# A change to a kernel

A Trainium2 kernel in raw Bass. Each change is traced through the code before it is run; then its result is given, and at the end why.

## The inputs

From the reference program:

~~~python
D_MODEL = 1024
BATCH = 1
SEQ = 256
DEPTH = 2
HEAD_DIM = 64
N_HEADS_A = D_MODEL // (2 * HEAD_DIM)
N_HEADS_B = D_MODEL // (2 * HEAD_DIM)
N_HEADS_C = D_MODEL // (2 * HEAD_DIM)
A_WIDTH = N_HEADS_A * HEAD_DIM
B_WIDTH = N_HEADS_B * HEAD_DIM
HYB_IN = 3 * A_WIDTH + 3 * B_WIDTH + N_HEADS_B
DIFF_QK = 2 * N_HEADS_C * HEAD_DIM
DIFF_V = N_HEADS_C * 2 * HEAD_DIM
D_FF = 2816
CONV_WIDTH = 3
ROPE_THETA = 10000.0
DILATED_PATTERNS = ((128, 1), (512, 4), (2048, 16))
BLOCK_Q = 128
NORM_EPS = 1e-6
SUBLN_EPS = 1e-5
N_EVEN = (DEPTH + 1) // 2
N_ODD = DEPTH // 2
GRID_W = 64
CTX_LEN = 256
N_EVEN_2 = (DEPTH + 1) // 2
N_ODD_2 = DEPTH // 2
BLK = 128
A_HEADS = 4
A_DIM = 128
A_WIDTH_2 = A_HEADS * A_DIM
A_CHUNK = 64
B_HEADS = 8
B_KV = 2
B_WIN = 128
C_HEADS = 8
C_KV = 2
D_HEADS = 8
NA_ROWS = 8
NA_COLS = 16
MIX_WIDTH = A_WIDTH_2 + B_HEADS * HEAD_DIM
EPS = 1e-6
NEG = -1e30
EVEN_COLS = sum(EVEN_SPLITS)
ODD_COLS = sum(ODD_SPLITS)
f32 = jnp.float32
def setup_inputs(seed=0):
    out = dict(first_inputs(seed))
    for name, value in second_inputs(seed + 1).items():
        if name != "x":
            out[name + "_2"] = value
    return out
def setup_inputs(seed=0):
    import zlib
    import numpy as np
    out = dict(_drawn_inputs(seed))
    spreads = {}
    factors = {'final_norm': 2.917,
     'diff_subln': 4.789,
     'ffn_conv_b': 7.195,
     'norm_g_2': 8.0,
     'ffn_conv_b_2': 8.0,
     'mlstm_head_g_2': 22.856,
     'swa_qk_g_2': 8.0,
     'swa_sink_2': 8.0,
     'gqa_qk_g_2': 8.0,
     'na_qk_g_2': 8.0,
     'na_rpb_2': 21.46}
    for name, (base, spread) in spreads.items():
        noise = np.random.default_rng([zlib.crc32(name.encode()), seed]).standard_normal(out[name].shape)
        drawn = base * np.exp(spread * noise) if base else spread * noise
        out[name] = jnp.asarray(drawn.astype(out[name].dtype))
    for name, factor in factors.items():
        out[name] = (out[name] * factor).astype(out[name].dtype)
    return out
~~~

## The kernel

This version passes the check below. Parts that the changes do not touch are left out, as marked.

~~~python
import math
from contextlib import ExitStack
import numpy as np
import concourse.bass as bass
from concourse import mybir
ALU = mybir.AluOpType
ACT = mybir.ActivationFunctionType
F32 = mybir.dt.float32
F32R = mybir.dt.float32r
AX_X = mybir.AxisListType.X
P = 128
D = 1024
KT = D // P
DH = 64
NH = 8
FF = 2816
FC = FF // P
SEQ = 256
TT = 4
CTX, LAT, ALL = (0, 1), (2, 3), (0, 1, 2, 3)
MH, MD = 4, 128
SLOTS = 3
SLOT = 2048
HALF = SLOT // 2
HIGHS = 4
BIG_N = 4 * 2836
# ... lines 27 to 43 left out
    count = ((delta >= 0) & (delta <= 128)).astype(int) + ((delta >= 0) & (delta % 4 == 0)) + ((delta >= 0) & (delta % 16 == 0))
# ... lines 45 to 73 left out
        self.name, self.eng, self.sem, self.noted, self.n = name, eng, sem, noted, 0
    def one(self, step=None):
        self.n += 1
        if step is not None:
            self.note(step)
        return 1
    def note(self, step):
        self.noted[step] = self.n
def program(nc, io, out, known, noted, debug=None):
    with ExitStack() as ctx:
# ... lines 84 to 99 left out
        att_rows_a = sb("attention_rows", 2048, F32, nt_at + KT * 512)
        att_rows_b = sb("attention_turned", 2048, F32, nt_at)
        big_at = used[0]
        big = sb("big", BIG_N)
# ... lines 104 to 115 left out
        sink = sb("sink", NH)
# ... lines 117 to 120 left out
        mod = sb("mod", 3 * 512)
# ... lines 122 to 126 left out
        mxs = sb("mxs", 4 * 8)
# ... lines 128 to 135 left out
        psum = [ctx.enter_context(nc.psum_tensor(f"bank{i}", [P, 512], F32)) for i in range(8)]
        def sem(name):
            return ctx.enter_context(nc.semaphore(name))
        tensor_done, vector_done, scalar_done, gpsimd_done = sem("tensor_done"), sem("vector_done"), sem("scalar_done"), sem("gpsimd_done")
# ... lines 140 to 151 left out
        SEM = {"T": tensor_done, "V": vector_done, "A": scalar_done, "G": gpsimd_done}
        def done(*step):
            return known.get(step, 0)
# ... lines 155 to 158 left out
        ident = const("ident")
# ... lines 160 to 163 left out
        wslot = ring[:, :].rearrange("p (s n) -> p s n", s=SLOTS)
        wlow = ring_low[:, :].rearrange("p (s n) -> p s n", s=SLOTS)
        whigh = ring_high[:, :].rearrange("p (s n) -> p s n", s=HIGHS)
        def pick(n, row, rows=slice(0, P)):
# ... lines 168 to 205 left out
        EARLY_MOD = [(0, 0), (0, 1)]
        LATE_MOD = [(0, i) for i in range(2, 6)] + [(1, i) for i in (0, 1, 3, 2, 4, 5)]
        MOD_UNITS = 4
        ada_slot = [work[:, 0:SLOT], work[:, SLOT:2 * SLOT]]
        ada_stream, issue = [], []
        mod_view = lambda s: s.rearrange("p (a n) -> p a n", a=2)
        def mod_source(layer, idx, unit):
            return io["ada_w_2"][layer][unit * 2 * P:(unit + 1) * 2 * P, idx * D:(idx + 1) * D].rearrange("(a p) n -> p a n", p=P)
        def add_modulation(parts):
            first_slot["modulation"] = len(stream)
            for layer, idx in parts:
                for unit in range(MOD_UNITS):
# ... lines 218 to 225 stand in the diff
            begin(ph)
            if ada is not None:
                ada_stream.extend(mod_source(layer, idx, unit) for layer, idx in ada for unit in range(MOD_UNITS))
            for f in range(FC):
                src = w.rearrange("(k p) (u f c) -> p u k f c", p=P, u=2, c=P)[:, :, :, f, :]
# ... lines 231 to 274 left out
            i.then_inc(tensor_done, T.one(("T", "half", m)))
# ... lines 276 to 285 left out
                    A.eng.wait_ge(tensor_done, done("T", "half", m - HIGHS))
# ... lines 287 to 326 left out
                A.eng.activation(XN[j], xt[:, tiles[j], :], ACT.Copy, scale=stat[:, 24 + j:25 + j]).then_inc(scalar_done, A.one(("A", ph, "xn", j)))
# ... lines 328 to 330 left out
                V.eng.tensor_scalar(XN[j], xt[:, tiles[j], :], stat[:, 24 + j:25 + j], None, ALU.mult).then_inc(vector_done, V.one(("V", ph, "xn", j)))
# ... lines 332 to 338 left out
                        i.then_inc(tensor_done, T.one(("T", ph, "k", k)))
        TMP = [gate[:, 1024:1536], gate[:, 1536:2048]]
# ... lines 341 to 347 left out
        def turn_x_T(T, ph, x_ph, half, free=()):
# ... lines 349 to 354 left out
            i.then_inc(tensor_done, T.one(("T", ph, "turned", half)))
# ... lines 356 to 368 left out
            i.then_inc(tensor_done, T.one(("T", ph, "rstd")))
# ... lines 370 to 376 left out
                V.eng.scalar_tensor_tensor(out=stat[:, 16:18], in0=stat[:, 36:38], scalar=EPS, in1=g2[:, :, 0], op0=ALU.mult, op1=ALU.add).then_inc(vector_done, V.one(("V", ph, "first")))
            else:
                V.eng.wait_ge(scalar_done, done("A", x_ph, "squares", 1))
                V.eng.tensor_scalar(stat[:, 16:18], s2[:, :, 0], EPS, None, ALU.add).then_inc(vector_done, V.one(("V", ph, "first")))
            V.eng.wait_ge(scalar_done, done("A", ph, "root"))
            V.eng.reciprocal(stat[:, 24:26], stat[:, 24:26]).then_inc(vector_done, V.one(("V", ph, "inverse")))
            V.eng.wait_ge(tensor_done, done("T", ph, "rstd"))
# ... lines 384 to 396 left out
                        V.eng.tensor_tensor(nTl[:, q, span(LAT)], turned_k(q), high, ALU.subtract).then_inc(vector_done, V.one(("V", ph, "low", q)))
# ... lines 398 to 405 left out
                V.eng.tensor_scalar(xt[:, t, :], work[:, j * D:(j + 1) * D], stat[:, 40 + j:41 + j], None, ALU.mult).then_inc(vector_done, V.one(("V", ph, "final tokens")))
# ... lines 407 to 450 left out
            i.then_inc(tensor_done, T.one(("T", "context", "turned")))
        def context_V(V, which):
            V.eng.wait_ge(tensor_done, done("T", "context", "turned"))
# ... lines 454 to 456 left out
                    V.eng.tensor_scalar(context_k(k), context_k(k), a, b, ALU.mult, ALU.add).then_inc(vector_done, V.one(("V", "context", "features", k)))
# ... lines 458 to 460 left out
                    V.eng.tensor_tensor(nTl[:, q, span(CTX)], context_k(q), nTh[:, q, span(CTX)].bitcast(F32), ALU.subtract).then_inc(vector_done, V.one(("V", "context", "low", q)))
# ... lines 462 to 472 left out
            i.then_inc(tensor_done, T.one(("T", ph, "turned", k)))
# ... lines 474 to 484 left out
                V.eng.tensor_scalar(diag(j), ident, stat[:, 24 + j:25 + j], None, ALU.mult).then_inc(vector_done, V.one(("V", ph, "diag")))
# ... lines 486 to 489 left out
                    V.eng.tensor_scalar(wide_k(k)[:, SEQ:2 * SEQ], wide_k(k)[:, SEQ:2 * SEQ], a, b, ALU.mult, ALU.add).then_inc(vector_done, V.one(("V", ph, "features", k)))
# ... lines 491 to 493 left out
                    V.eng.tensor_tensor(nTl[:, q, :], wide_k(q), nTh[:, q, :].bitcast(F32), ALU.subtract).then_inc(vector_done, V.one(("V", ph, "low", q)))
# ... lines 495 to 502 left out
                    A.eng.wait_ge(tensor_done, done("T", ph, "turned", k))
# ... lines 504 to 514 left out
                    V.eng.wait_ge(tensor_done, done("T", ph, "k", k))
# ... lines 516 to 521 left out
                            V.eng.tensor_scalar(dst, src, a, None, ALU.mult).then_inc(vector_done, V.one(("V", ph, "features", k)))
                        else:
                            V.eng.tensor_scalar(dst, src, a, b, ALU.mult, ALU.add).then_inc(vector_done, V.one(("V", ph, "features", k)))
# ... lines 525 to 533 left out
                A.eng.activation(nTh[:, k, span(tiles)], TMP[k % 2][:, 0:len(tiles) * P], ACT.Copy).then_inc(scalar_done, A.one(("A", ph, "high", k)))
# ... lines 535 to 565 left out
                            i.then_inc(tensor_done, T.one(("T", ph, "piece", p["n"])))
# ... lines 567 to 570 left out
        def proj_T(T, ph, cuts, pieces, banks, between, normed=None, gates=None, first=0):
# ... lines 572 to 596 left out
                            i.then_inc(tensor_done, T.one(("T", ph, "piece", p["n"])))
# ... lines 598 to 607 left out
                    E.eng.wait_ge(tensor_done, done("T", ph, "piece", p["n"]))
# ... lines 609 to 612 left out
                        E.eng.tensor_copy(to, view(src)).then_inc(E.sem, E.one(("V", ph, "piece", p["n"])))
                    else:
                        E.eng.wait_ge(E.sem, E.n)
                        E.eng.activation(to, view(src), func).then_inc(E.sem, E.one(("A", ph, "piece", p["n"])))
# ... lines 617 to 622 left out
        def residual_V(V, ph, parts, gated, first=0, end=None):
# ... lines 624 to 630 left out
                V.eng.tensor_tensor(xt[:, t, a:b], xt[:, t, a:b], src, ALU.add).then_inc(vector_done, V.one(("V", ph, "x", n)))
# ... lines 632 to 682 left out
        def heads_rms_A(A, ph, n):
            A.eng.wait_ge(vector_done, done("V", ph, "inverse"))
            A.eng.wait_ge(scalar_done, A.n)
            A.eng.activation(rms[:, 0:n], rms[:, 0:n], ACT.Sqrt).then_inc(scalar_done, A.one(("A", ph, "rstd")))
# ... lines 687 to 703 left out
            i.then_inc(tensor_done, T.one(("T", ph, "turn", g)))
        def turns_T(T, ph, groups, banks=tuple(range(8)), needs=()):
            for g in range(len(groups)):
                turn_T(T, ph, groups, g, banks, needs if g == 0 else ())
        def turns_evac(E, ph, groups, which, banks=tuple(range(8))):
            for g in which:
                srcs, dst, scale = groups[g]
                if "VA"[g % 2] != E.name:
                    continue
                E.eng.wait_ge(tensor_done, done("T", ph, "turn", g))
                src = psum[banks[g % len(banks)]][:, 0:len(srcs) * P]
                if E.name == "V":
                    if scale == 1.0:
                        E.eng.wait_ge(E.sem, E.n)
                        E.eng.tensor_copy(dst, src).then_inc(E.sem, E.one(("V", ph, "turn", g)))
                    else:
                        E.eng.wait_ge(E.sem, E.n)
                        E.eng.tensor_scalar(dst, src, scale, None, ALU.mult).then_inc(E.sem, E.one(("V", ph, "turn", g)))
# ... lines 722 to 727 stand in the diff
                while units == 0 and at < turns:
                    next(steps)
                    at += 1
                for u in range(units):
                    next(dense)
                    while at * units < (u + 1) * turns:
# ... lines 734 to 737 left out
        def in_banks(pieces, banks):
            held = {}
# ... lines 740 to 744 left out
        def in_T(T, ph, cuts, pieces, normed, between={}):
# ... lines 746 to 757 left out
                                    i.then_inc(tensor_done, T.one(("T", ph, "piece", p["n"])))
# ... lines 759 to 839 left out
        def out_V(V, ph, tiles, banks, gated=False):
            for r in range(2):
                for c in range(2):
                    for q in range(2):
                        for j, t in enumerate(tiles):
                            n = len(tiles) * c + j
                            if r == 1 and q == 1:
                                V.eng.wait_ge(tensor_done, done("T", ph, "piece", n))
                                cols = xt[:, t, c * 512:c * 512 + 512]
                                if gated:
                                    at = t // 2 * D + c * 512
# ... lines 851 to 855 left out
        def out_A(A, ph, tiles, banks, gates=None):
            for r in range(2):
                if r == 1 and gates is not None:
                    gates(A)
                for c in range(2):
                    for q in range(2):
                        for j, t in enumerate(tiles):
                            n = len(tiles) * c + j
                            last = j == len(tiles) - 1
                            if r == 1 and q == 1:
                                if n == 0:
                                    A.eng.activation(stat[:, 32:33], const("ident", 0, 1), ACT.Sqrt).then_inc(scalar_done, A.one())
                                A.eng.wait_ge(vector_done, done("V", ph, "x", n))
                                A.eng.activation(psum[banks[n]][:, :], xt[:, t, c * 512:c * 512 + 512], ACT.Square, scale=D ** -0.5,
                                                 accum_out=stat[:, 2 * t + c:2 * t + c + 1]).then_inc(scalar_done, A.one(("A", ph, "squares", n)))
                            if last:
# ... lines 872 to 885 stand in the diff
            return 0 <= s < len(steps) and steps[s] is not None and "side" in steps[s]
        def buffer(way, s, x):
            return 2 * (s % (way["RT"] + 1)) + x
        def pair_T(T, ph, steps, way):
            RT, RP = way["RT"], way["RP"]
            turned, scored = [None], [None]
            def bank_free():
                if turned[0] is not None:
                    T.eng.wait_ge(SEM[turned[0][0]], done(*turned[0]))
            def turn(q, heads):
                n = steps[q]["n"]
                bank_free()
                T.eng.wait_ge(vector_done, done("V", ph, "probs", q))
                for x in heads:
                    for c in range(n // P):
                        at = (x * n if len(heads) == 2 else 0) + c * P
# ... lines 902 to 904 left out
            for s in range(len(steps) + RP):
# ... lines 906 to 940 left out
                if is_pair(steps, s - RP) and steps[s - RP]["tile"] != 0:
                    q = s - RP
                    j = steps[q]
                    T.eng.wait_ge(scalar_done, done("A", ph, "turned", q, 1))
                    for e, step in j["value_needs"]:
                        T.eng.wait_ge(SEM[e], done(*step))
                    if j["open"] and j["group"] >= 1:
                        T.eng.wait_ge(scalar_done, done("A", ph, "group", j["group"] - 1))
                        T.eng.wait_ge(vector_done, done("V", ph, "group", j["group"] - 1))
                    n = j["n"]
                    for c in range(n // P):
# ... lines 952 to 958 stand in the diff
                            l, r = (pt, head["v"][c]) if tok else (head["v"][c], pt)
                            i = T.eng.matmul(psum[way["sum_bank"]][rows_, cols], l, r, start=(first and c == 0), stop=(last and c == n // P - 1))
                    i.then_inc(tensor_done, T.one(("T", ph, "out", q)))
                    T.note(("T", ph, "sum", j["group"]))
                yield
        def pair_V(V, ph, steps, way, aside={}):
            RT, RP = way["RT"], way["RP"]
            for s in range(len(steps) + RP):
                if is_pair(steps, s):
                    j = steps[s]
                    if is_pair(steps, s - RT - 1):
                        V.eng.wait_ge(tensor_done, done("T", ph, "turn", s - RT - 1, 1))
                    for x, head in enumerate(j["heads"]):
                        b = buffer(way, s, x)
                        mn = mxs[:, b:b + 1]
                        bank = psum[way["scores"][x]][:, 0:j["n"]]
                        V.eng.wait_ge(tensor_done, done("T", ph, "scores", s, x))
                        if j["mask"] is not None:
                            V.eng.tensor_tensor_reduce(out=way["probs"](b, j["n"]), in0=bank, in1=j["mask"],
                                                       scale=1.0, scalar=(3e38 if head["sink"] is None else head["sink"]), op0=ALU.add, op1=ALU.min,
                                                       accum_out=mn).then_inc(vector_done, V.one(("V", ph, "read", s, x)))
# ... lines 980 to 995 left out
                if is_pair(steps, s):
# ... lines 997 to 1005 left out
                    for x, head in enumerate(j["heads"]):
                        pb = way["probs"](b + x, j["n"])
                        if head["factor"] is None:
                            V.eng.tensor_scalar(pb, pb, r[:, x:x + 1], None, ALU.mult).then_inc(vector_done, V.one())
                        else:
                            V.eng.tensor_scalar(pb, pb, r[:, x:x + 1], head["factor"], ALU.mult, ALU.mult).then_inc(vector_done, V.one())
                    V.note(("V", ph, "probs", s))
                if is_pair(steps, s - RP) and steps[s - RP]["close"] is not None and steps[s - RP]["close"][2] is not None:
                    j = steps[s - RP]
                    cols, high, low = j["close"]
                    V.eng.wait_ge(scalar_done, done("A", ph, "group", j["group"]))
                    V.eng.tensor_tensor(low, psum[way["sum_bank"]][:, cols], high.bitcast(F32), ALU.subtract).then_inc(vector_done, V.one(("V", ph, "group", j["group"])))
                yield
        def pair_A(A, ph, steps, way, aside={}):
            RT, RP = way["RT"], way["RP"]
            def turned(q, heads):
                n = steps[q]["n"]
                A.eng.wait_ge(tensor_done, done("T", ph, "turn", q, heads[-1]))
# ... lines 1024 to 1031 stand in the diff
                to = way["turned"](q)[:, heads[0] * n:(heads[-1] + 1) * n]
                A.eng.activation(to, psum[way["turn_bank"]][:, 0:len(heads) * n], ACT.Copy).then_inc(scalar_done, A.one(("A", ph, "turned", q, heads[-1])))
            for s in range(len(steps) + RP):
                if way["wide"] and is_pair(steps, s - RT):
                    turned(s - RT, (0, 1) if steps[s - RT]["n"] <= 256 else (0,))
                if is_pair(steps, s):
                    j = steps[s]
                    if j["mask"] is None and is_pair(steps, s - RT - 1):
                        A.eng.wait_ge(tensor_done, done("T", ph, "turn", s - RT - 1, 1))
                    for x, head in enumerate(j["heads"]):
                        b = buffer(way, s, x)
                        mn = mxs[:, b:b + 1]
                        A.eng.wait_ge(vector_done, done("V", ph, "max", s, x))
                        pb = way["probs"](b, j["n"])
                        A.eng.activation(pb, pb if j["mask"] is not None else psum[way["scores"][x]][:, 0:j["n"]], ACT.Exp, bias=mn, scale=-1.0,
                                         accum_out=mxs[:, 8 + b:9 + b]).then_inc(scalar_done, A.one(("A", ph, "read", s, x)))
# ... lines 1048 to 1290 left out
        def mod_unit_T(T, layer, unit, w, a, to):
            k = 2 * unit + a
            for j in range(4):
                i = T.eng.matmul(to[32 * j:32 * j + 32, :], silu_k[:, k, 2 - 2 * layer:34 - 2 * layer], w[:, a, j * MOD_N:(j + 1) * MOD_N],
                                 start=(k == 0), stop=(k == KT - 1))
            return i
# ... lines 1297 to 1304 left out
        def mod_rows_V(V, layer, idx, sums):
            if (layer, idx) == EARLY_MOD[0]:
                V.eng.wait_ge(adab_in, 16 * 8 * 2)
            V.eng.wait_ge(tensor_done, done("T", "mod sums", layer, idx))
            V.eng.wait_ge(vector_done, V.n)
            V.eng.tensor_tensor(mod_cols(idx), sums, mod_cols(idx), ALU.add).then_inc(vector_done, V.one(("V", "mod rows", layer, idx)))
        def mod_flat_T(T, layer, idx, to):
            T.eng.wait_ge(vector_done, done("V", "mod rows", layer, idx))
            picks = const("ident").rearrange("p (j r) -> p j r", r=32)[:, :, 2 * layer:2 * layer + 2]
            for half in range(2):
                i = T.eng.matmul(to[:, 8 * half:8 * half + 8], mod_cols(idx)[:, half * P:(half + 1) * P], picks, start=True, stop=True)
            i.then_inc(tensor_done, T.one(("T", "mod flat", layer, idx)))
        def mod_flat_V(V, layer, idx, of):
            V.eng.wait_ge(tensor_done, done("T", "mod flat", *((layer, idx) if (layer, idx) in LATE_MOD else EARLY_MOD[-1])))
            at = layer * 64 + FLAT[idx] * 16
            V.eng.tensor_copy(modcol[:, at:at + 16].rearrange("p (j h s) -> p h j s", j=4, h=2), of.rearrange("p (h j s) -> p h j s", h=2, j=4)).then_inc(vector_done, V.one(("V", "mod flat", layer, idx)))
            if idx in (1, 4):
                m = 0 if idx == 1 else 1
                g3 = veccol[:, 32 + layer * 16 + m * 8:32 + layer * 16 + m * 8 + 8].rearrange("p (k o) -> p k o", o=1).to_broadcast([P, KT, 2])
                V.eng.wait_ge(vector_done, V.n)
                V.eng.scalar_tensor_tensor(
                    out=acol[:, layer * 32 + m * 16:layer * 32 + (m + 1) * 16].rearrange("p (k s) -> p k s", s=2),
                    in0=modcol[:, at:at + 16].rearrange("p (k s) -> p k s", s=2),
                    scalar=1.0, in1=g3, op0=ALU.add, op1=ALU.mult).then_inc(vector_done, V.one(("V", "mod flat", layer, idx)))
            if (layer, idx) == (0, 1):
                tokens_a = acol[:, 0:16].rearrange("p (k s) -> p k s", s=2)[:, :, 1]
                V.eng.wait_ge(vector_done, V.n)
                V.eng.tensor_tensor(tokens_a, tokens_a, veccol[:, 80:88], ALU.mult).then_inc(vector_done, V.one(("V", "mod flat", layer, idx)))
        EARLY_FLAT = lambda g: psum[5][:, 16 * g:16 * g + 16]
        def early_flat_T(T):
            for g, (layer, idx) in enumerate(EARLY_MOD):
                mod_flat_T(T, layer, idx, EARLY_FLAT(g))
# ... lines 1337 to 1386 stand in the diff
                for j in range(4):
                    i = T.eng.matmul(psum[bank + 2 * streams.index(s) + j // 2][:, j % 2 * MOD_N:(j % 2 + 1) * MOD_N], pick(P, 32 * j + 2 * layer + s),
                                     mod_cols(idx), start=True, stop=True)
            i.then_inc(tensor_done, T.one(("T", ph, "gates")))
        def gates_A(A, ph, streams, up=None, bank=4):
            if up is not None:
                A.eng.wait_ge(vector_done, done("V", up, "low", FC - 1))
            A.eng.wait_ge(tensor_done, done("T", ph, "gates"))
            for s in streams:
                for half in range(2):
                    A.eng.wait_ge(scalar_done, A.n)
                    A.eng.activation(gate[:, s * D + half * 512:s * D + half * 512 + 512], psum[bank + 2 * streams.index(s) + half][:, :], ACT.Copy).then_inc(scalar_done, A.one(("A", ph, "gates")))
# ... lines 1399 to 1607 left out
        def mlstm_T(T, ph):
            def sums(g):
                h, d = g // 2, g % 2
                T.eng.wait_ge(vector_done, done("V", ph, "pt", 4 * h + 3))
                if g >= 1:
                    T.eng.wait_ge(vector_done, done("V", ph, "h", g - 1))
                for t in range(4):
                    srcs = [s for s in range(4) if t in REACH[d][s]]
                    for m, s in enumerate(srcs):
                        i = T.eng.matmul(psum[SUMS[t // 2]][:, (t % 2) * W:(t % 2 + 1) * W], PT(d, s)[:, t * P:(t + 1) * P],
                                         vals3(s)[:, h, :], start=(m == 0), stop=(m == len(srcs) - 1))
                i.then_inc(tensor_done, T.one(("T", ph, "sum", g)))
            def qk(n):
                h, s = n // 4, n % 4
                if n >= 1:
                    T.eng.wait_ge(vector_done, done("V", ph, "pt", n - 1))
                a = SEQ if s >= 2 else 0
                T.eng.matmul(psum[QK][:, a:512], f512(4 + h)[:, s * P:(s + 1) * P], f512(h)[:, a:512], start=True, stop=True).then_inc(tensor_done, T.one(("T", ph, "qk", n)))
            T.eng.wait_ge(vector_done, done("V", "2.0 turn", "turn", 6))
            T.eng.wait_ge(scalar_done, done("A", "2.0 turn", "turn", 7))
            yield
            for h in range(MH + 1):
                if h >= 1:
                    sums(2 * h - 2)
                yield
                if h >= 1:
                    sums(2 * h - 1)
                if h < MH:
                    qk(4 * h)
                yield
                for s in range(1, 4 if h < MH else 1):
                    qk(4 * h + s)
                    yield
# ... lines 1641 to 1662 left out
        def mlstm_V(V, ph):
            def finish(g):
                h, d = g // 2, g % 2
                V.eng.wait_ge(tensor_done, done("T", ph, "sum", g))
                banks = [psum[SUMS[i]][:, 0:2 * W].rearrange("p (t e) -> p t e", e=W) for i in range(2)]
                r = st2[:, 0:4]
                for i in range(2):
                    V.eng.tensor_copy(st2[:, 4 + 2 * i:6 + 2 * i], banks[i][:, :, MD]).then_inc(vector_done, V.one())
                V.eng.wait_ge(vector_done, V.n)
                V.eng.scalar_tensor_tensor(out=r, in0=st2[:, 4:8], scalar=-1.0, in1=st2[:, 4:8], op0=ALU.mult, op1=ALU.max).then_inc(vector_done, V.one())
                e = mcol[:, d * 32 + 16:d * 32 + 32].rearrange("p (t h) -> p t h", h=MH)[:, :, h]
                V.eng.wait_ge(vector_done, V.n)
                V.eng.tensor_tensor(r, r, e, ALU.max).then_inc(vector_done, V.one())
                V.eng.wait_ge(vector_done, V.n)
                V.eng.reciprocal(r, r).then_inc(vector_done, V.one())
                hh = big[:, :].rearrange("p (t e) -> p t e", e=S3)[:, :, h * P:(h + 1) * P]
                rb = r.rearrange("p (t o) -> p t o", o=1).to_broadcast([P, 4, P])
                to = hh if d == 0 else final_g[:, 512:1024].rearrange("p (t e) -> p t e", e=P)
                for i in range(2):
                    V.eng.wait_ge(vector_done, V.n)
                    V.eng.tensor_tensor(to[:, 2 * i:2 * i + 2, :], banks[i][:, :, 0:MD], rb[:, 2 * i:2 * i + 2, :], ALU.mult).then_inc(vector_done, V.one())
                V.note(("V", ph, "h", g))
                if d == 1:
                    V.eng.wait_ge(vector_done, V.n)
                    V.eng.tensor_tensor(hh, hh, to, ALU.add).then_inc(vector_done, V.one())
            yield
            for h in range(MH + 1):
                if h >= 1:
                    finish(2 * h - 2)
                yield
                for s in range(4 if h < MH else 0):
                    n = 4 * h + s
                    V.eng.wait_ge(tensor_done, done("T", ph, "qk", n))
                    if h >= 1 and s == 0:
                        V.eng.wait_ge(tensor_done, done("T", ph, "sum", 2 * h - 1))
                    for d in range(2):
                        V.eng.wait_ge(scalar_done, done("A", ph, "w", 8 * h + 2 * s + d))
                        for a, b in runs(REACH[d][s]):
                            V.eng.tensor_tensor(PT(d, s)[:, a:b], psum[QK][:, a:b], WT(2 * s + d)[:, a:b], ALU.mult).then_inc(vector_done, V.one())
                    V.note(("V", ph, "pt", n))
                    if h >= 1 and s == 2:
                        finish(2 * h - 1)
                    yield
            finish(2 * MH - 1)
            V.note(("V", ph, "done"))
            yield
# ... lines 1709 to 2158 left out
        js, jl = tile_pairs(jobs_e(0)), tile_pairs(jobs_e(1))
        for j in jl:
            j["group"] += 4
        turns_m = turns_mout()
        out_done = [("G", ("G", "mo", "out", t)) for t in ALL]
        MOUT_AT = (10, 11, 12, 13)
        ATTN, ML = "2.0 attention", "ml"
# ... lines 2166 to 2181 stand in the diff
            next(attention)
            next(modulation, None)
            next(attention)
            for u in range(1 + 5 * MH + 2):
                if modulation_first:
                    next(modulation, None)
                next(recurrent)
                if not modulation_first:
                    next(modulation, None)
                if u % 5 != 4:
                    next(attention)
            for _ in recurrent:
                pass
            for _ in attention:
                next(modulation, None)
            for _ in modulation:
                pass
# ... lines 2199 to 2353 left out
        def _(pool):
            G = Progress("G", pool, gpsimd_done, noted)
# ... lines 2356 to 2390 left out
~~~

## The check

Each version is built for the chip and then run in the instruction-level simulator with its race detector on. The run must end, and the outputs must be finite and agree with the reference within bounds. A version can fail by a data race, a semaphore race, a deadlock, NaN or inf, wrong values, a read of memory that it has not written, or a refusal by the build. The simulator fills memory that was never written with NaN and refuses most reads of bytes that still belong to an earlier tile.

## Change 1, to the kernel above

~~~diff
--- before.py
+++ after.py
@@ -218,8 +218,8 @@
                     n = len(stream) - first_slot["modulation"]
                     if n == 0:
                         issue.append(("rows out", None))
-                    if n in (1, 2):
-                        issue.extend(("rows in", h) for h in (2 * n - 2, 2 * n - 1))
+                    if n in (1, 3):
+                        issue.extend(("rows in", h) for h in (n - 1, n))
                     stream.append((mod_source(layer, idx, unit), mod_view))
                     issue.append(("weights", len(stream) - 1))
         def add_up(ph, w, ada=None):
@@ -722,6 +722,130 @@
                 else:
                     E.eng.wait_ge(E.sem, E.n)
                     E.eng.activation(dst, src, ACT.Copy, scale=scale).then_inc(E.sem, E.one(("A", ph, "turn", g)))
+        chunks = lambda a: a.rearrange("p (c q) -> p c q", q=SEQ)
+        SCORED, TURNED, SUMMED = (3, 4), 0, 7
+        old_queries = lambda x: big[:, :].rearrange("p (t e) -> p t e", e=S3)[:, :, 2064 + MH + SEQ * x:2064 + MH + SEQ * (x + 1)]
+        rows_of = lambda s, x, n: att_rows_a[:, 512 * (2 * (s % 2) + x):512 * (2 * (s % 2) + x) + n]
+        def joined(group, n, x):
+            b = x if n > 256 else 0
+            part = chunks(att_rows_b[:, 1024 * b:1024 * b + 1024]) if group % 2 == 0 else old_queries(b)
+            return part if n > 256 else part[:, 2 * x:2 * x + 2, :]
+        def heads_of(n):
+            return ((0,), (1,)) if n > 256 else ((0, 1),)
+        def att_T(T, ph, steps):
+            count, held = len(steps), None
+            for s in range(count + 3):
+                if s < count:
+                    j = steps[s]
+                    if s >= 1:
+                        e = "V" if steps[s - 1]["mask"] is not None else "A"
+                        T.eng.wait_ge(SEM[e], done(e, ph, "read", s - 1, 1))
+                    for (a, b, terms), (_, _, others) in zip(j["heads"][0]["scores"], j["heads"][1]["scores"]):
+                        for m in range(len(terms)):
+                            for x, (l, r) in enumerate((terms[m], others[m])):
+                                i = T.eng.matmul(psum[SCORED[x]][:, a:b], l, r, start=(m == 0), stop=(m == len(terms) - 1))
+                                if m == len(terms) - 1 and b == j["n"]:
+                                    i.then_inc(tensor_done, T.one(("T", ph, "scores", s, x)))
+                yield
+                if 0 <= s - 1 < count:
+                    q = s - 1
+                    n = steps[q]["n"]
+                    for heads in heads_of(n):
+                        if held is not None:
+                            T.eng.wait_ge(scalar_done, done(*held))
+                        for x in heads:
+                            T.eng.wait_ge(vector_done, done("V", ph, "probs", q, x))
+                            for c in range(n // P):
+                                at = (x * n if len(heads) == 2 else 0) + c * P
+                                i = T.eng.transpose(psum[TURNED][:, at:at + P], rows_of(q, x, n)[:, c * P:(c + 1) * P], ident)
+                        i.then_inc(tensor_done, T.one(("T", ph, "turn", q, heads[-1])))
+                        held = ("A", ph, "turned", q, heads[-1])
+                if 0 <= s - 2 < count and steps[s - 2]["tile"] == 1:
+                    j = steps[s - 2]
+                    g, n = j["group"], j["n"]
+                    T.eng.wait_ge(scalar_done, done("A", ph, "turned", s - 2, 1))
+                    T.eng.wait_ge(scalar_done, done("A", ph, "group", g - 1))
+                    T.eng.wait_ge(vector_done, done("V", ph, "group", g - 1))
+                    for c in range(n // P):
+                        for x, head in enumerate(j["heads"]):
+                            i = T.eng.matmul(psum[SUMMED][head["out"][0], 0:SEQ], head["v"][c], joined(g, n, x)[:, c, :], start=(c == 0), stop=(c == n // P - 1))
+                    i.then_inc(tensor_done, T.one(("T", ph, "sum", g)))
+                yield
+        def att_V(V, ph, steps, aside):
+            count = len(steps)
+            for s in range(count + 3):
+                if s < count:
+                    j = steps[s]
+                    V.eng.wait_ge(tensor_done, done("T", ph, "turn", s - 2, 1))
+                    for x, head in enumerate(j["heads"]):
+                        b = 2 * (s % 2) + x
+                        mn = mxs[:, b:b + 1]
+                        bank = psum[SCORED[x]][:, 0:j["n"]]
+                        V.eng.wait_ge(tensor_done, done("T", ph, "scores", s, x))
+                        if j["mask"] is not None:
+                            V.eng.tensor_tensor_reduce(out=rows_of(s, x, j["n"]), in0=bank, in1=j["mask"], scale=1.0, scalar=head["sink"],
+                                                       op0=ALU.add, op1=ALU.min, accum_out=mn).then_inc(vector_done, V.one(("V", ph, "read", s, x)))
+                        else:
+                            V.eng.tensor_reduce(mn, bank, AX_X, ALU.min).then_inc(vector_done, V.one())
+                            V.eng.wait_ge(vector_done, V.n)
+                            V.eng.tensor_tensor(mn, mn, head["sink"], ALU.min).then_inc(vector_done, V.one())
+                        V.note(("V", ph, "max", s, x))
+                for step in aside.get(s, []):
+                    step(V)
+                yield
+                if 0 <= s - 1 < count:
+                    q = s - 1
+                    b = 2 * (q % 2)
+                    den, r = mxs[:, 8 + b:10 + b], mxs[:, 24 + b:26 + b]
+                    V.eng.wait_ge(scalar_done, done("A", ph, "exp", q, 1))
+                    V.eng.tensor_tensor(den, den, mxs[:, 16 + b:18 + b], ALU.add).then_inc(vector_done, V.one())
+                    V.eng.wait_ge(vector_done, V.n)
+                    V.eng.reciprocal(r, den).then_inc(vector_done, V.one())
+                    V.eng.wait_ge(vector_done, V.n)
+                    for x in range(2):
+                        pb = rows_of(q, x, steps[q]["n"])
+                        V.eng.tensor_scalar(pb, pb, r[:, x:x + 1], None, ALU.mult).then_inc(vector_done, V.one(("V", ph, "probs", q, x)))
+                if 0 <= s - 3 < count and steps[s - 3]["close"] is not None:
+                    j = steps[s - 3]
+                    cols, high, low = j["close"]
+                    V.eng.wait_ge(scalar_done, done("A", ph, "group", j["group"]))
+                    V.eng.tensor_tensor(low, psum[SUMMED][:, cols], high.bitcast(F32), ALU.subtract).then_inc(vector_done, V.one(("V", ph, "group", j["group"])))
+                yield
+        def att_A(A, ph, steps, aside):
+            count = len(steps)
+            for s in range(count + 3):
+                if s < count:
+                    j = steps[s]
+                    if j["mask"] is None:
+                        A.eng.wait_ge(tensor_done, done("T", ph, "turn", s - 2, 1))
+                    for x, head in enumerate(j["heads"]):
+                        b = 2 * (s % 2) + x
+                        mn = mxs[:, b:b + 1]
+                        A.eng.wait_ge(vector_done, done("V", ph, "max", s, x))
+                        pb = rows_of(s, x, j["n"])
+                        A.eng.activation(pb, pb if j["mask"] is not None else psum[SCORED[x]][:, 0:j["n"]], ACT.Exp, bias=mn, scale=-1.0,
+                                         accum_out=mxs[:, 8 + b:9 + b]).then_inc(scalar_done, A.one(("A", ph, "read", s, x)))
+                        A.eng.activation(mxs[:, 16 + b:17 + b], head["sink"], ACT.Exp, bias=mn, scale=-1.0).then_inc(scalar_done, A.one(("A", ph, "exp", s, x)))
+                if 0 <= s - 3 < count and steps[s - 3]["close"] is not None:
+                    j = steps[s - 3]
+                    cols, dst, _ = j["close"]
+                    A.eng.wait_ge(tensor_done, done("T", ph, "sum", j["group"]))
+                    A.eng.activation(dst, psum[SUMMED][:, cols], ACT.Copy).then_inc(scalar_done, A.one(("A", ph, "group", j["group"])))
+                for step in aside.get(s, []):
+                    step(A)
+                yield
+                if 0 <= s - 1 < count:
+                    q = s - 1
+                    j = steps[q]
+                    n, g = j["n"], j["group"]
+                    A.eng.wait_ge(tensor_done, done("T", ph, "sum", g - 2))
+                    tile = slice(j["tile"] * P, (j["tile"] + 1) * P)
+                    for heads in heads_of(n):
+                        A.eng.wait_ge(tensor_done, done("T", ph, "turn", q, heads[-1]))
+                        b = chunks(att_rows_b[:, 1024 * heads[0]:1024 * heads[0] + 1024]) if g % 2 == 0 else old_queries(heads[0])
+                        A.eng.activation(b[:, 0:len(heads) * n // P, tile], psum[TURNED][:, 0:len(heads) * n].rearrange("p (c q) -> p c q", q=P),
+                                         ACT.Copy).then_inc(scalar_done, A.one(("A", ph, "turned", q, heads[-1])))
+                yield
         def weave(dense, steps, plan):
             for units, turns in plan:
                 at = 0
@@ -872,14 +996,8 @@
                                 ahead(A, first_half[ph] + 4 * r + 2 * c + q + 1 + HIGHS - (2 if r == 1 and c == 1 and q == 1 else 0))
                             yield
         NARROW = dict(wide=False, RT=2, RP=3, scores=(4, 5), turn_bank=6, sum_bank=7, probs=lambda b, n: work[:, 256 * b:256 * b + n], turned=lambda s: work[:, 1536 + 512 * (s % 2):2048 + 512 * (s % 2)])
-        chunks = lambda a: a.rearrange("p (c q) -> p c q", q=SEQ)
         WIDE = dict(wide=True, RT=1, RP=2, scores=(4, 5), turn_bank=6, sum_bank=7, probs=lambda b, n: work[:, 512 * b:512 * b + n],
                     both=lambda group: [chunks(a) for a in ([work[:, 2048:3072], work[:, 3072:4096]] if group % 2 == 0 else [final_g[:, :], gate[:, 0:1024]])])
-        old_queries = lambda x: big[:, :].rearrange("p (t e) -> p t e", e=S3)[:, :, 2064 + MH + SEQ * x:2064 + MH + SEQ * (x + 1)]
-        JOINT = dict(wide=True, RT=1, RP=2, scores=(3, 4), turn_bank=0, sum_bank=7, probs=lambda b, n: att_rows_a[:, 512 * b:512 * b + n],
-                     both=lambda group: [chunks(att_rows_b[:, 1024 * x:1024 * x + 1024]) if group % 2 == 0 else old_queries(x) for x in range(2)])
-        def joined(way, group, n, x):
-            return way["both"](group)[x if n > 256 else 0][:, (2 * x if n <= 256 else 0):(2 * x if n <= 256 else 0) + n // P, :]
         def is_pair(steps, s):
             return 0 <= s < len(steps) and steps[s] is not None and "heads" in steps[s]
         def is_side(steps, s):
@@ -952,7 +1070,7 @@
                         for x, head in enumerate(j["heads"]):
                             rows_, cols, first, last, tok = head["out"]
                             if j["tile"] is not None:
-                                pt = joined(way, j["group"], n, x)[:, c, :]
+                                pt = way["both"](j["group"])[x][:, c, :]
                                 i = T.eng.matmul(psum[way["sum_bank"]][rows_, 0:SEQ], head["v"][c], pt, start=(c == 0), stop=(c == n // P - 1))
                                 continue
                             pt = way["turned"](q)[:, x * n + c * P:x * n + (c + 1) * P]
@@ -1024,8 +1142,7 @@
                 if steps[q]["tile"] is not None:
                     A.eng.wait_ge(tensor_done, done("T", ph, "sum", steps[q]["group"] - 2))
                     tile = slice(steps[q]["tile"] * P, (steps[q]["tile"] + 1) * P)
-                    wide = way["both"](steps[q]["group"])[heads[0] if n > 256 else 0][:, 0:len(heads) * n // P, tile]
-                    A.eng.activation(wide, psum[way["turn_bank"]][:, 0:len(heads) * n].rearrange("p (c q) -> p c q", q=P), ACT.Copy).then_inc(scalar_done, A.one(("A", ph, "turned", q, heads[-1])))
+                    A.eng.activation(way["both"](steps[q]["group"])[heads[0]][:, :, tile], psum[way["turn_bank"]][:, 0:n].rearrange("p (c q) -> p c q", q=P), ACT.Copy).then_inc(scalar_done, A.one(("A", ph, "turned", q, heads[-1])))
                     return
                 if is_pair(steps, q - 2):
                     A.eng.wait_ge(tensor_done, done("T", ph, "out", q - 2))
@@ -1337,50 +1454,43 @@
         def early_flat_V(V):
             for g, (layer, idx) in enumerate(EARLY_MOD):
                 mod_flat_V(V, layer, idx, EARLY_FLAT(g))
-        LATE_BANKS = (6,) * 8 + (1, 2)
-        LATE_TURNS = [4, 2, 2, 0] + [4, 4, 0] * 6 + [4, 4] + [3, 3, 2] * 2
-        late_sums, late_flat = (lambda g: psum[LATE_BANKS[g]][:, 0:MOD_N]), (lambda g: psum[LATE_BANKS[g]][:, MOD_N:MOD_N + 16])
-        def late_done(g):
-            return ("V", "mod flat" if LATE_MOD[g][1] in FLAT else "mod rows", *LATE_MOD[g])
+        LATE_TURNS = [2, 2, 2, 2] + [3, 3, 2] * 7 + [2] * 8
+        LATE_FLAT = [part for part in LATE_MOD if part[1] in FLAT]
+        late_sums, late_flat = psum[6][:, 0:MOD_N], (lambda i: psum[5][:, 16 * i:16 * i + 16])
         def late_mod_T(T):
-            n, ended = 0, None
-            for take in LATE_TURNS + [0]:
-                if ended is not None and LATE_MOD[ended][1] in FLAT:
-                    mod_flat_T(T, *LATE_MOD[ended], late_flat(ended))
-                ended = None
+            n = 0
+            for take in LATE_TURNS:
                 for _ in range(take):
-                    g, unit, a = n // (2 * MOD_UNITS), n // 2 % MOD_UNITS, n % 2
+                    (layer, idx), unit, a = LATE_MOD[n // (2 * MOD_UNITS)], n // 2 % MOD_UNITS, n % 2
                     u = first_slot["modulation"] + n // 2
                     if a == 0:
                         T.eng.wait_ge(slot_full[u % SLOTS], 16 * (u // SLOTS + 1))
-                    if n % (2 * MOD_UNITS) == 0:
-                        if g == 0:
-                            T.eng.wait_ge(vector_done, done("V", "2.0 in", "piece", 20))
-                        elif g < 8:
-                            T.eng.wait_ge(vector_done, done(*late_done(g - 1)))
-                        elif g == 8:
-                            T.eng.wait_ge(vector_done, done("V", "ml", "done"))
-                    i = mod_unit_T(T, LATE_MOD[g][0], unit, mod_view(wslot[:, u % SLOTS, :]), a, late_sums(g))
+                    if n == 0:
+                        T.eng.wait_ge(vector_done, done("V", "2.0 in", "piece", 20))
+                    elif n % (2 * MOD_UNITS) == 0:
+                        T.eng.wait_ge(vector_done, done("V", "mod rows", *LATE_MOD[n // (2 * MOD_UNITS) - 1]))
+                    i = mod_unit_T(T, layer, unit, mod_view(wslot[:, u % SLOTS, :]), a, late_sums)
                     if a == 1:
                         i.then_inc(tensor_done, T.one(("T", "slot", u)))
                     n += 1
                     if n % (2 * MOD_UNITS) == 0:
-                        T.note(("T", "mod sums", *LATE_MOD[g]))
-                        ended = g
+                        T.note(("T", "mod sums", layer, idx))
                 yield
             assert n == 2 * MOD_UNITS * len(LATE_MOD)
+            T.eng.wait_ge(vector_done, done("V", "ml", "done"))
+            for i, part in enumerate(LATE_FLAT):
+                mod_flat_T(T, *part, late_flat(i))
+            yield
         def late_mod_V(V):
-            n, ended = 0, [None, None]
-            for take in LATE_TURNS + [0, 0, 0]:
-                if ended[0] is not None and LATE_MOD[ended[0]][1] in FLAT:
-                    mod_flat_V(V, *LATE_MOD[ended[0]], late_flat(ended[0]))
-                ended = [ended[1], None]
-                if ended[0] is not None:
-                    mod_rows_V(V, *LATE_MOD[ended[0]], late_sums(ended[0]))
+            n = 0
+            for take in LATE_TURNS + [0]:
+                if n and n % (2 * MOD_UNITS) == 0 and ("V", "mod rows", *LATE_MOD[n // (2 * MOD_UNITS) - 1]) not in V.noted:
+                    mod_rows_V(V, *LATE_MOD[n // (2 * MOD_UNITS) - 1], late_sums)
                 n += take
-                if take and n % (2 * MOD_UNITS) == 0:
-                    ended[1] = n // (2 * MOD_UNITS) - 1
                 yield
+            for i, part in enumerate(LATE_FLAT):
+                mod_flat_V(V, *part, late_flat(i))
+            yield
         def gates_T(T, ph, idx, streams, layer, bank=4):
             T.eng.wait_ge(vector_done, done("V", "mod rows", layer, idx))
             for s in streams:
@@ -2166,16 +2276,16 @@
         def first_mix_T(T):
             T.eng.wait_ge(scalar_done, done("A", "2.0 in", "piece", 19))
             T.eng.wait_ge(vector_done, done("V", "2.0 turn3", "turn", 4))
-            both_of(pair_T(T, ATTN, js + jl, JOINT), mlstm_T(T, ML), late_mod_T(T))
+            both_of(att_T(T, ATTN, js + jl), mlstm_T(T, ML), late_mod_T(T))
             turns_T(T, "2.0 turn2", turns_m, (4, 0, 1, 2), out_done)
         def first_mix_V(V):
             aside = {MOUT_AT[t]: [lambda V, t=t: mout_sum_V(V, "mo", t)] for t in ALL}
             aside[MOUT_AT[3]].append(lambda V: mout_inverse_V(V, "mo"))
-            both_of(pair_V(V, ATTN, js + jl, JOINT, aside), mlstm_V(V, ML), late_mod_V(V), True)
+            both_of(att_V(V, ATTN, js + jl, aside), mlstm_V(V, ML), late_mod_V(V), True)
             turn_split_V(V, "2.0 turn2", turns_m, (4, 0, 1, 2))
         def first_mix_A(A):
             out_high = lambda n: ahead_step("2.0 out", n)
-            both_of(pair_A(A, ATTN, js + jl, JOINT, {14: [lambda A: heads_rms_A(A, "mo", TT * MH)], 15: [out_high(1)], 16: [out_high(3)], 17: [out_high(4)]}),
+            both_of(att_A(A, ATTN, js + jl, {14: [lambda A: heads_rms_A(A, "mo", TT * MH)], 15: [out_high(1)], 16: [out_high(3)], 17: [out_high(4)]}),
                     mlstm_A(A, ML), iter(()))
             turn_split_A(A, "2.0 turn2", turns_m, (4, 0, 1, 2))
         def both_of(attention, recurrent, modulation, modulation_first=False):
~~~

### Trace

1. The diff, in order.
 - `add_modulation`: the second pair of "rows in" issues moves from n = 2 to n = 3.
 - New `att_T`, `att_V`, `att_A`: banks 3, 4 (scores), 0 (turned), 7 (sums); buffers `att_rows_a`, `att_rows_b`, `old_queries`, `mxs`.
 - `JOINT` goes; `pair_T` and `pair_A` lose their joined form.
 - `LATE_TURNS` becomes 33 entries; the late sums are now all in bank 6; all late flats move to bank 5, after "ml done".
 - `first_mix_*` call the new generators.

2. Rows in. For n = 1 the pair is (0, 1), for n = 3 it is (2, 3): the same four halves in the same order. Does one more weight ahead of them block? That weight is modulation unit 2, and with 3 slots it needs only a slot from before the modulation. Unit 3, which needs unit 0 released, still follows. No wait for a modulation slot is added in front of the rows.

3. Call schedule. The groups of `js + jl` run to 7 with tiles 0 and 1, so 16 steps, 19 loop trips, 38 attention calls. `both_of` makes 2 calls before the loop. In 23 trips it skips u = 4, 9, 14, 19, giving 19 more, 21 in total; 17 are left for the tail. The recurrent generators yield 23 times: T is 1 + 4*5 + 2, V is 1 + 4*5 + 1 + 1. Attention call 21 is s = 10, first half, directly after V's recurrent call at u = 22, which ends with `V.note(("V", ph, "done"))`. The aside at `MOUT_AT[0]` = 10 therefore finds the recurrent result finished. The A aside at 14 follows V's inverse at 13.

4. Can the attention calls deadlock? T issues scores(s) at call 2s+1 and turn(q) at 2q+4; V writes probs(q) at 2q+4; A copies turned(q) at 2q+4. T waits for V's probs, V waits only for A exp(q) from 2q+1, and A waits for T's turn. For n above 256 there are two halves: T's second half waits `held`, the A copy of the first half, whose own wait is on the first turn. Sums are at T call 2q+6, A's group at 2q+7, V's group at 2q+8; the next sums come at 2q+10. Early names such as turn -2 or group -1 give `known.get(step, 0)` = 0. No cycle.

5. Buffers. `rows_of` reaches 512*3 + 512 = 2048, the width of `att_rows_a`. Step s reuses the rows of s-2 after `done("T", ph, "turn", s - 2, 1)`. The `mxs` ranges are 0:4, 8:12, 16:20, 24:28 of 32. For masked steps V reads the score bank and A works on rows; for unmasked steps A reads it after V's "max", and T waits on A's "read". Reciprocal and the probability multiplies each have a `V.n` wait in front. These hold.

6. Joined buffers. For n = 256, head x reads chunks 2x:2x+2 and the writer fills 4 chunks; for n = 512, each head has its own 4. Group g's writer waits for sum g-2, which is T call 4g, before A call 4g+4. In bank 7 T waits for both A's and V's group g-1. Head sinks are now taken as never None and factors as absent; the job builders are left out, so that stays open.

7. Late sums. 2*4 + 8*7 + 2*8 = 80 = 8*10. The groups end at T calls 4, 7, ..., 25, 29, 33. V adds the rows at the next call, and T's first matmul of the next group waits for that "mod rows". V call 5 waits on sums from T call 4, and T call 5 waits on V call 5, which stands before V's recurrent step of that trip. No loop. The last group is added at V call 34. A's first `out_high` is in attention call 31, after T's modulation call 33 beside attention call 30, so the last slots are released.

8. Late flats. T call 34 waits "ml done" and runs `for i, part in enumerate(LATE_FLAT): mod_flat_T(T, *part, late_flat(i))`. Six parts go to `psum[5][:, 16*i:16*i+16]`, columns 0:96 of one bank, all four quadrants. Inside, T waits only for "mod rows" of each part, already met for parts 0 to 5; nothing waits for V's read of the previous flat.

9. V's side. `mod_flat_V` waits `done("T", "mod flat", *((layer, idx) if (layer, idx) in LATE_MOD else EARLY_MOD[-1]))`. All six parts are in `LATE_MOD`, so V waits for its own flat only: (0, 3) is flat 0 and its copy reads bank 5, columns 0:16. T's flat 1 writes columns 16:32 of the same bank. Does anything order the two? V's increment from reading flat 0 is not awaited by T, and V does not wait for flat 1 before reading flat 0. The early pair in bank 5 has exactly that missing wait, through `EARLY_MOD[-1]`. The PSUM page of the Trainium skill says a TensorE write and a VectorE read on one bank and quadrant collide even at disjoint columns, and that the guard must be by bank, not address.

10. Does the schedule hide it? V reaches its flats at call 35, after attention call 32, while T issues them after attention call 31. V's attention call 32 needs exp(14) and scores(15), both earlier than T's flats, so no wait brings T's last flat before V's first read. V has reductions to do first and would probably arrive late in time, so only the ordering is missing. In the replaced code each flat had the bank alone: the next group in bank 6 waited for `late_done(g - 1)`, which for a flat part was V's flat copy.

11. Forecast. Attention buffers, row issue and slot release hold on the printed lines. The unordered pair in bank 5, T's flat i+1 against V's copy of flat i, stands with no closing wait. A detector that works by ordering reports a bank conflict; one that needs overlap in time may let it through. The first failure expected is a data race on bank 5.

Verdict before the run: it fails with a data race (chance of passing: 42 in 100).

### Result

The version failed with a data race.

~~~text
PsumBankConflict: PSUM bank conflict (core 0): DVE READ(bank5) and the earlier PE WRITE(bank5) both use PSUM bank 5, partitions 0-31, and nothing orders them: the earlier instruction is PE instruction #4938 and engine DVE is only synchronized with PE instructions through #4928.
Prior Instruction I-10755 :  PE Matmult out=[dt.float32@bank5_set+88:[[512, 128], [1, 8]]] in=[dt.float32@con_64_set+2:[[3328, 128], [32, 4], [1, 2]], dt.float32@mod_74_set+1152:[[1536, 128], [1, 128]]] start_tensor_calc=True stop_tensor_calc=True tile_size=(128, 128) tile_position=(0, 0)  update:S[tensor_done]++1
Current Instruction I-17102 : DVE TensorCopy wait:S[tensor_done]>=572 out=[dt.float32@modcol_75_set+32:[[128, 128], [2, 2], [4, 4], [1, 2]]] in=[dt.float32@bank5_set:[[512, 128], [1, 16]]]  update:S[vector_done]++1
~~~

## Trying a fix

Step 9 found this: `tensor_done` at 572 covers only flat 0, ending at PE #4928. PE #4938 is the second half of flat 5, column 16*5+8 = 88 of bank 5, unordered against V's copy of columns 0:16 into `modcol` column 32.

~~~diff
--- before.py
+++ after.py
@@ -1433,5 +1433,5 @@
             i.then_inc(tensor_done, T.one(("T", "mod flat", layer, idx)))
         def mod_flat_V(V, layer, idx, of):
-            V.eng.wait_ge(tensor_done, done("T", "mod flat", *((layer, idx) if (layer, idx) in LATE_MOD else EARLY_MOD[-1])))
+            V.eng.wait_ge(tensor_done, done("T", "mod flat", *(LATE_FLAT[-1] if (layer, idx) in LATE_MOD else EARLY_MOD[-1])))
             at = layer * 64 + FLAT[idx] * 16
             V.eng.tensor_copy(modcol[:, at:at + 16].rearrange("p (j h s) -> p h j s", j=4, h=2), of.rearrange("p (h j s) -> p h j s", h=2, j=4)).then_inc(vector_done, V.one(("V", "mod flat", layer, idx)))
~~~

Every late copy now waits for T's flat of (1, 4), after which T writes no flat to bank 5. T issues all six at call 34 and needs only `ml done` and rows that V has added by call 34, so V's wait at call 35 closes no cycle. No increment is added. The remaining risk is a second conflict hidden by this one, likely at a later user of bank 5 on a left-out line. Chance of passing: 82 in 100.

The patched version passed the check.

The pass confirms that making each late copy wait for the flat of (1, 4) closes the bank 5 pair, and that neither a deadlock nor the feared later conflict shows; the patched version was not run on a chip. It cures the fault. It gives up V's copy of one flat running beside T's later flats, which shared the bank. A wait in `late_mod_T` for V's copy before each next flat would also order them.

## Why change 1 failed

The Trainium skill's PSUM page has the rule that decides it: guard PSUM by bank and quadrant, since accesses by two engines collide even at disjoint columns. Before the change, the groups in bank 6 were kept apart by `late_done(g - 1)`, and the last two groups went to banks 1 and 2, one each.

On a chip the PSUM page gives status 1004 and mostly wrong reads where the accesses overlap; whether they overlap here depends on timing (not run).

The trace in hindsight. Steps 8 and 9 decided it and hold: six flats in bank 5, with V waiting only for its own. The counts of steps 3 and 7 also hold when recounted: 23 recurrent yields, 21 attention calls before the tail, 80 turns. The result settles step 11's doubt: this checker goes by ordering, so likely timing does not excuse the pair. Step 3's 16 steps and step 6's sinks and factors rested on left-out lines; the patched version, which keeps the attention code, bears them out as far as the check goes. No second fault showed.

To carry over. When PSUM results that each had their own bank or a wait between them are batched into one bank, check that each TensorE write and each read by another engine on the same bank and quadrant are ordered: either the first reader waits for the last write, or each next write waits for the read before it. A wait for the write of the reader's own columns is not enough while later writes to the bank may follow.
